# A change to a kernel

A Trainium2 kernel in raw Bass. Each change is traced through the code before it is run; then its result is given, and at the end why.

## The inputs

From the reference program:

~~~python
D_MODEL = 1024
BATCH = 1
SEQ = 256
DEPTH = 2
CHUNK = 64
DN_HEADS = 8
DN_DK = 128
DN_DV = 128
DN_WIDTH = DN_HEADS * DN_DK
CONV_K = 4
SA_HEADS = 8
SA_HD = 128
SA_WIDTH = SA_HEADS * SA_HD
IDX_HEADS = 8
IDX_HD = 64
TOPK_MAX = 256
Q_BLOCK = 128
XA_HEADS = 4
XA_HD = 256
XA_WIDTH = XA_HEADS * XA_HD
N_MEM = 256
ROPE_THETA = 500000.0
ROPE_DIV = 4
D_FF = ((8 * D_MODEL // 3 + 255) // 256) * 256
N_BRANCH = 3
NORM_EPS = 1e-6
IN_SIZES = (DN_WIDTH, DN_WIDTH, DN_HEADS * DN_DV, DN_HEADS * DN_DV, DN_HEADS, DN_HEADS,
            SA_WIDTH, SA_WIDTH, SA_WIDTH, IDX_HEADS * IDX_HD, IDX_HD, IDX_HEADS,
            XA_WIDTH, N_BRANCH * D_MODEL)
N_IN = sum(IN_SIZES)
GRID_W = 64
CTX_LEN = 256
N_EVEN = (DEPTH + 1) // 2
N_ODD = DEPTH // 2
N_MOD = 6
EPS = 1e-6
ROPE_BASE = 10000.0
POOL_WINDOWS = (2, 4, 8, 16)
POOL_GROUP = D_MODEL // 16
POOL_WIDTH = POOL_GROUP * len(POOL_WINDOWS)
DIFF_HEAD_DIM = 64
DIFF_V_DIM = 2 * DIFF_HEAD_DIM
MLA_HEADS = D_MODEL // 128
def setup_inputs(seed=0):
    out = dict(first_inputs(seed))
    for name, value in second_inputs(seed + 1).items():
        if name != "x":
            out[name + "_2"] = value
    return out
def setup_inputs(seed=0):
    import zlib
    import numpy as np
    out = dict(_drawn_inputs(seed))
    spreads = {}
    factors = {'norm_mem': 5.749,
     'dn_norm': 3.416,
     'mod_b_2': 2.856,
     'pool_scale_2': 2.674,
     'q_norm_g_2': 5.73,
     'kv_norm_g_2': 4.273}
    for name, (base, spread) in spreads.items():
        noise = np.random.default_rng([zlib.crc32(name.encode()), seed]).standard_normal(out[name].shape)
        drawn = base * np.exp(spread * noise) if base else spread * noise
        out[name] = __import__('jax').numpy.asarray(drawn.astype(out[name].dtype))
    for name, factor in factors.items():
        out[name] = (out[name] * factor).astype(out[name].dtype)
    return out
~~~

## The kernel

This version passes the check below. Parts that the changes do not touch are left out, as marked.

~~~python
import math
from contextlib import ExitStack
import numpy as np
import concourse.bass as bass
from concourse import mybir
F32 = mybir.dt.float32
I32 = mybir.dt.int32
F32R = mybir.dt.float32r
ACT = mybir.ActivationFunctionType
ALU = mybir.AluOpType
AXX = mybir.AxisListType.X
P = 128
D = 1024
KT = D // P
T = 256
NP2 = T // P
DEPTH = 2
CHUNK = 64
NCH = T // CHUNK
DNH = 8
SAH = 8
XAH = 4
TOPK = T // 4
F_HID = 2816
FT = F_HID // P
NE = 8
DH = 6
MH = 8
EPS = 1e-6
NEG = -1e30
TAKEN = -3e38
RING = 6
BANKS = 8
MODS = 6 * KT
RAW = 8
RAW_STEPS = 3
HOOKS = 8
DN = 33
SA = 28
CONV_AT = tuple(q for q in range(13, 36) if q % 5 != 4)
MOD_COLS = 256
MOD_GROUPS = MODS // 2
MODS_ALONE = 12
MIXED = 36
mixed_at = lambda i: 3 * (i // 2) + i % 2
ROPE_AT = ((0, 1, 2), (3, 4, 5), (6, 7, 8), (9, 10))
SLAB = KT * P
TWO_PI_PARTS = (6.28125, 0.0019350051879882812, 3.019916e-07)
ROUND = 12582912.0
LAM_INIT = 0.8 - 0.6 * math.exp(0.0)
ROWS = (256, 256, 194, 128, 102, 86, 74, 66)
ROWS_AT = tuple(sum(ROWS[:r]) for r in range(NE + 1))
assert all(n >= min(T, 2 * T // (r + 1)) for r, n in enumerate(ROWS))
TILES = tuple((r, j, ROWS_AT[r] + P * j, min(P, ROWS[r] - P * j)) for r in range(NE) for j in range((ROWS[r] + P - 1) // P))
# ... lines 55 to 60 stand in the diff
    for out_row, in_row, sign in pairs:
        r[in_row, out_row] = sign
    return r
def make_consts():
    i = np.arange(P)
    same = (i[:, None] // CHUNK) == (i[None, :] // CHUNK)
    c = {}
    c["ident"] = np.eye(P, dtype=np.float32)
    c["ones"] = np.ones((P, P), np.float32)
    c["upto"] = ((i[:, None] <= i[None, :]) & same).astype(np.float32)
    c["after"] = ((i[:, None] > i[None, :]) & same).astype(np.float32)
    for n in range(2):
        c[f"chunk{n}"] = np.repeat((i // CHUNK == n).astype(np.float32)[:, None], P, 1)
    c["strict"] = ((i[:, None] > i[None, :]) & same).astype(np.float32)
    c["incl"] = ((i[:, None] <= i[None, :]) & same).astype(np.float32)
    for k in range(6):
        b = 1 << k
        c[f"merge{k}"] = ((i[:, None] // (2 * b) == i[None, :] // (2 * b))
                          & (i[:, None] % (2 * b) >= b) & (i[None, :] % (2 * b) < b)).astype(np.float32)
    c["rot_sa"] = rotation([(r, r + 16, -1.0) for r in range(16)] + [(r + 16, r, 1.0) for r in range(16)])
    ri = rotation([(b + r, b + r + 8, -1.0) for b in (0, 64) for r in range(8)]
                  + [(b + r + 8, b + r, 1.0) for b in (0, 64) for r in range(8)])
    c["rot_ix"] = ri
    dup = np.zeros((P, P), np.float32)
    for m in range(P):
        dup[m % 64, m] = 1.0
    c["dup"] = dup
    duprot = np.zeros((P, P), np.float32)
    for m in range(P):
        duprot[:64, m] = ri[:64, m % 64]
    c["dup_rot"] = duprot
    invf = np.zeros((P, 2), np.float32)
    for r in range(32):
        invf[r, 0] = 500000.0 ** (-((r % 16) * 2.0 / 32))
    for r in range(P):
        if r % 64 < 16:
            invf[r, 1] = 500000.0 ** (-(((r % 64) % 8) * 2.0 / 16))
    c["invf"] = invf
    adm = np.zeros((P, P + 2 * P), np.float32)
    for p in range(2):
        key = np.arange(P * (p + 1)) // CHUNK
        query = (P * p + i) // CHUNK
        adm[:, P * p:P * p + P * (p + 1)] = np.where(key[None, :] <= query[:, None], 0.0, NEG)
    c["admit"] = adm
    c["before"] = (i[:, None] < i[None, :]).astype(np.float32)
    c["count1"] = np.repeat(np.arange(1, T + 1, dtype=np.float32)[None], P, 0)
    c["slot1"] = np.stack([i + 1, i + 1 + P], axis=1).astype(np.float32)
    e = np.arange(NE)
    c["lower"] = np.repeat((e[None, :] < e[:, None]).astype(np.float32).reshape(1, -1), P, 0)
    c["expert"] = np.repeat(e[None].astype(np.float32), P, 0)
    c["expert_slab"] = np.repeat((EXPERT_SLABS * e[None]).astype(np.float32), P, 0)
    c["tie"] = np.repeat((NE - 1 - e[None]).astype(np.float32), P, 0)
    return c
def pack(parts):
    at, off = {}, 0
    for name, a in parts.items():
        at[name] = (off, a.shape[1])
        off += a.shape[1]
    return np.ascontiguousarray(np.concatenate(list(parts.values()), axis=1)), at
def make_consts_2():
    i, t = np.arange(P), np.arange(T)
    rot = rotation([(b + h + r, b + h + r + 16, -1.0) for b in (0, 64) for h in (0, 32) for r in range(16)]
                   + [(b + h + r + 16, b + h + r, 1.0) for b in (0, 64) for h in (0, 32) for r in range(16)])
    row, col = (t // 64).astype(np.float32), (t % 64).astype(np.float32)
    inv = (np.float32(10000.0) ** (-np.arange(16, dtype=np.float32) / 16)).astype(np.float32)
    ang = np.zeros((P, T), np.float32)
    for r in range(P):
        ang[r] = (row if r % 64 < 32 else col) * inv[r % 16]
    count = np.zeros((P, 2, T), np.float32)
    for r in range(P):
        for s in range(2):
            w = (2, 4, 8, 16)[2 * s + r // 64]
            count[r, s] = 1.0 / (np.clip(t + w // 2, 0, T) - np.clip(t - w // 2, 0, T))
    return rot, np.concatenate([np.cos(ang), np.sin(ang), count.reshape(P, 2 * T)], axis=1).astype(np.float32)
CONSTS, CAT = pack(make_consts())
ROT_AX, TABLES_2 = make_consts_2()
VEC_WIDTHS = dict(norm_mix=16, norm_mem=16, norm_ffn=16, norm_final=8, dn_norm=2, conv=192, b_gate=48,
                  a_log=16, dt_bias=16, cond=16, norm1=16, norm2=16, mod_b=96, pool_scale=2, lam=4,
                  q_norm=4, kv_norm=2, final_2=8, router=64)
VAT, _o = {}, 0
# ... lines 141 to 148 left out
        self.banks = [ctx.enter_context(nc.psum_tensor(f"bank{b}", [P, 512], F32)) for b in range(BANKS)]
    def sem(self, stage):
        if stage not in self.sems:
            self.sems[stage] = self.ctx.enter_context(self.nc.semaphore(stage))
            self.counted[stage] = 0
        return self.sems[stage]
# ... lines 155 to 173 left out
        self.c, self.eng, self.name = counts, eng, name
        self.latest = None
    def count(self, stage=None, tag=None, by=1):
        stage = stage or f"{self.name}_step"
        n = self.c.advance(stage, by)
        if tag is not None:
            self.c.found[(stage, tag)] = n
        self.latest = (stage, n)
        return self.c.sem(stage), by
# ... lines 183 to 186 left out
    def last(self):
        stage, n = self.latest
        return self.c.sem(stage), n
# ... lines 190 to 208 left out
    def add(self, name, source, n, width=SLAB, first=0, split=False):
        self.phases[name] = (source, self.total, n, width, first)
        self.total += n
        if split:
            self.split[name] = self.split_total
            self.split_total += n
# ... lines 215 to 217 left out
def load_experts(sync, stream, ring, c, slab_of):
    source, g0, _, _, _ = stream.phases["moe"]
    sync.wait_ge(*c.at("experts_ranked", "all"))
    for r in range(NE):
        at = sync.value_load(slab_of[0:1, r:r + 1], min_val=0, max_val=EXPERT_SLABS * (NE - 1))
# ... lines 223 to 313 left out
        last = te.c.nc.tensor.matmul(ps[:, 0:cols], k["ones"], squares[:, i, 0:cols],
                                     start=i == 0, stop=i == tiles - 1)
# ... lines 316 to 326 left out
def norm_vector(ve, tag, src, gain, root, out, tiles, cols, streams=None):
# ... lines 328 to 348 left out
    ve.c.nc.vector.scalar_tensor_tensor(out=low[:, i, :], in0=src[:, i, :], scalar=gain[:, i:i + 1], in1=high[:, i, :],
                                        op0=ALU.mult, op1=ALU.subtract).then_inc(*ve.count("raw_split", (tag, i)))
def normed_tiles(ve, tag, src, gain, root, hn):
    for i in range(KT):
        ve.c.nc.vector.scalar_tensor_tensor(out=hn[:, i, :], in0=src[:, i, :], scalar=gain[:, i:i + 1], in1=root,
                                            op0=ALU.mult, op1=ALU.mult).then_inc(*ve.count("normed_tile", (tag, i)))
# ... lines 355 to 361 left out
        last = ve.c.nc.vector.tensor_tensor(low[:, i, :], hn[:, i, :], high[:, i, :], ALU.subtract)
# ... lines 363 to 368 left out
        last = te.c.nc.tensor.matmul(ps[:, 0:cols], k["ones"], squares[:, i, 0:cols], start=i == 0, stop=i == tiles - 1)
# ... lines 370 to 389 left out
        last = sc.c.nc.scalar.activation(squares[:, 2 * j:2 * j + 2, :], src[:, 2 * j:2 * j + 2, :], ACT.Square)
    last.then_inc(*sc.count("squared", tag))
def scaled_tiles(ve, tag, src, gain, root, out, first=0, end=KT):
    for i in range(first, end):
        ve.c.nc.vector.scalar_tensor_tensor(out=out[:, i, :], in0=src[:, i, :], scalar=gain[:, i:i + 1], in1=root,
                                            op0=ALU.mult, op1=ALU.mult).then_inc(*ve.count("normed_tile", (tag, i)))
# ... lines 396 to 399 left out
def shifted_low(ve, tag, normed, shift, high, low, first=0, end=KT):
    for i in range(first, end):
        ve.eng.wait_ge(*ve.c.at("shifted", (tag, i)))
        ve.c.nc.vector.scalar_tensor_tensor(out=low[:, i, :], in0=normed[:, i, :], scalar=shift[:, i:i + 1], in1=high[:, i, :],
                                            op0=ALU.add, op1=ALU.subtract).then_inc(*ve.count("shift_split", (tag, i)))
# ... lines 405 to 430 left out
def att_tensor(te, k, tag, units, P_of, PT_of, ident, beside=None):
    nc = te.c.nc
    n = len(units)
    def logits(u):
        x = units[u]
        for b, bank in enumerate(x["logits"]):
            te.eng.wait_ge(*te.take((tag, "logits", u, b)))
            ps = te.bank
            for col, width, pairs in bank:
                for j, (lhsT, rhs) in enumerate(pairs):
                    last = nc.tensor.matmul(ps[:, col:col + width], lhsT, rhs, start=j == 0,
                                            stop=j == len(pairs) - 1)
# ... lines 443 to 452 left out
    def out(u):
# ... lines 454 to 457 left out
        for col, pairs in x["out"](PT_of(u)):
            for j, (lhsT, rhs) in enumerate(pairs):
                last = nc.tensor.matmul(ps[:, col:col + P], lhsT, rhs, start=j == 0, stop=j == len(pairs) - 1)
# ... lines 461 to 471 left out
def att_vector(ve, tag, units, P_of, mx, sm, scale, combine=None, kept=None, beside=None, after=0):
# ... lines 473 to 507 left out
    def back(u):
# ... lines 509 to 515 left out
        if combine is not None:
            first, second = kept[:, u:u + 1], sm[:, u % ATT_BUF, 1:2]
# ... lines 518 to 537 left out
def att_scalar(sc, tag, units, P_of, PT_of, mx, sm, scale=None, beside=None, kept=None):
    nc = sc.c.nc
    n = len(units)
    def exps(u):
        x = units[u]
        sc.eng.wait_ge(*sc.c.at("maxed", (tag, u)))
        if x["mask"] is None:
# ... lines 545 to 547 left out
            for b, bank in enumerate(x["logits"]):
                ps = sc.c.bank((tag, "logits", u, b))[:, 0:512].rearrange("p (s k) -> p s k", s=len(bank))
                for i in range(len(bank)):
                    total = sm[:, u % ATT_BUF, at:at + 1] if kept is None or at else kept[:, u:u + 1]
# ... lines 552 to 583 left out
def rounded_tensor(te, stream, name, rounded):
# ... lines 585 to 588 left out
    def products(q, turn, pairs, ready=None, summed=None, used=True):
        slot, g = (s0 + q) % 3, g0 + q
        te.eng.wait_ge(c.sem(f"slab_done{g % RING}"), turn + (g // RING + 1))
        for out, kk, xh, xl, start, stop in pairs:
# ... lines 593 to 595 left out
            nc.tensor.matmul(out, wh, xh, start=start, stop=False, skip_group_check=True)
            nc.tensor.matmul(out, wl, xh, start=False, stop=False, skip_group_check=True)
            last = nc.tensor.matmul(out, wh, xl, start=False, stop=stop, skip_group_check=True)
# ... lines 599 to 631 left out
def split_gemm_tensor(te, stream, name, tag, rounded, x, cols=T, part=None, ready=None, tiles=KT):
    _, g0, n, _, _ = stream.phases[name]
    first, end = part or (0, n)
# ... lines 635 to 655 left out
def split_gemm_read(rd, stream, name, tag, read, copy_slab=None, part=None):
    _, g0, n, _, _ = stream.phases[name]
    first, end = part or (0, n)
# ... lines 659 to 688 left out
def ffn_tensor(te, stream, name, tag, rounded, x, hidden, steps, raw=None, ready=None, normed=None, between=None, hook=None):
# ... lines 690 to 694 left out
    def gate_up(q, turn, bank, x=x):
        for part in range(2):
            out = c.banks[bank][:, part * T:(part + 1) * T]
            products(q + part, turn, [(out, kk, x[0][:, kk, 0:T], x[1][:, kk, 0:T], kk == 0, kk == KT - 1)
                                      for kk in range(KT)], ready if q + part == 0 else None)
# ... lines 700 to 790 left out
def ffn_vector(ve, stream, name, tag, ring, rounded, silu, exact, hidden, tick, steps, raw=None, root=None, hook=None):
# ... lines 792 to 821 left out
    def period(f, turn):
        hidden_of(f, turn)
        for q in range(3 * f + 3, 3 * f + 6):
            rest_of_slab(q, turn)
    if raw:
        rest_of_slab(3, 0)
        raw("root")
        scaled_gate(0)
        rest_of_slab(4, 0)
        hidden_of(0, 0)
        rest_of_slab(5, 0)
        raw("split")
        for q in range(6, 8):
            rest_of_slab(q, 0)
        scaled_gate(1)
        rest_of_slab(8, 0)
        hidden_of(1, 0)
        scaled_gate(2)
        for f in range(2, HOOKS if hook else 4):
            period(f, 0)
            if hook:
                hook(f)
    else:
        for f in range(HOOKS):
            period(f, 0)
            hook(f)
    n = HOOKS if hook else 4
    with ve.eng.Fori(0, (steps - 2 - n) // 2) as turn:
        period(n, turn)
        period(n + 1, turn)
    period(steps - 2, 0)
    hidden_of(steps - 1, 0)
    c.advance("weighed", 3 * steps)
    c.advance("hidden_ready", steps)
    ve.latest = ("hidden_ready", h0 + steps)
    ve.eng.wait_ge(*ve.last())
    for b in (4, 5):
        nc.vector.memset(tick[:, b:b + 1], 0.0).then_inc(*ve.emptied((tag, "ffn", b)))
def tiles_of(r):
    return [(n, j, at, rows) for n, (rank, j, at, rows) in enumerate(TILES) if rank == r]
def expert_slab(r, n, s, down):
    if down:
        return r * EXPERT_SLABS + (EXPERT_SLABS - 2 if n == MOE_CHUNKS - 1 else 8 + 6 * n) + s
    return r * EXPERT_SLABS + (s if n == 0 else 6 * n - 2 + s)
def expert_loop(eng, body):
    body(0, 0)
    with eng.Fori(0, (MOE_CHUNKS - 3) // 2) as turn:
        body(1, turn)
        body(2, turn)
    body(MOE_CHUNKS - 2, 0)
def experts_tensor(te, stream, rounded, picked, acted, hid, rows_out, spots, ident):
    _, g0, _, _, _ = stream.phases["moe"]
    s0 = stream.split["moe"]
    nc, c = te.c.nc, te.c
    mm = nc.tensor.matmul
    high, low = rounded
    for b in range(BANKS):
        te.eng.wait_ge(*te.take(("moe", b), bank=b))
    def slab(q, turn):
        te.eng.wait_ge(c.sem(f"slab_done{(g0 + q) % RING}"), turn * 2 + ((g0 + q) // RING + 1))
        return (s0 + q) % 3
    def gate_up(r, n, turn):
        for s in range(4):
            slot = slab(expert_slab(r, n, s, False), turn)
            for _, j, at, rows in tiles_of(r):
                out = c.banks[4 + 2 * ((r + n) % 2) + j][0:rows, :]
                for kk in range(2):
                    i = 2 * s + kk
                    wh, wl = high[:, slot, 512 * kk:512 * (kk + 1)], low[:, slot, 512 * kk:512 * (kk + 1)]
                    xh, xl = picked[0][:, i, at:at + rows], picked[1][:, i, at:at + rows]
                    mm(out, xh, wh, start=i == 0, stop=False)
                    mm(out, xh, wl, start=False, stop=False)
                    last = mm(out, xl, wh, start=False, stop=i == KT - 1)
            last.then_inc(c.sem("split_used"), 1)
    def turned(r, n, turn):
        te.eng.wait_ge(c.sem("moe_hidden"), turn * 2 + (MOE_CHUNKS * r + n + 1))
        for _, j, at, rows in tiles_of(r):
            ps = c.banks[4 + 2 * ((r + n) % 2) + j]
            for f in range(2):
                last = nc.tensor.transpose(ps[:, f * P:f * P + rows], acted[0:rows, (r + n) % 2, j, f * P:(f + 1) * P], ident[0:rows, 0:rows])
# ... lines 902 to 908 stand in the diff
            for _, j, at, rows in tiles_of(r):
                hh, hl = (a[:, (r + n) % 2, j, f, 0:rows] for a in hid)
                for half in range(2):
                    out = c.banks[2 * j + half][0:rows, :]
                    wh, wl = high[:, slot, 512 * half:512 * (half + 1)], low[:, slot, 512 * half:512 * (half + 1)]
                    mm(out, hh, wh, start=n == 0 and f == 0, stop=False, skip_group_check=True)
                    mm(out, hh, wl, start=False, stop=False, skip_group_check=True)
                    last = mm(out, hl, wh, start=False, stop=n == MOE_CHUNKS - 1 and f == 1, skip_group_check=True)
            last.then_inc(c.sem("split_used"), 1)
    def scatter(r):
# ... lines 919 to 927 stand in the diff
        gate_up(r, 0, 0)
        if r:
            scatter(r - 1)
        def body(n, turn):
            turned(r, n, turn)
            gate_up(r, n + 1, turn)
            down(r, n, turn)
        expert_loop(te.eng, body)
        turned(r, MOE_CHUNKS - 1, 0)
        down(r, MOE_CHUNKS - 1, 0)
    scatter(NE - 1)
def experts_scalar(sc, stream, ring, high, acted, hid, rows_out, row_w):
    _, g0, _, _, _ = stream.phases["moe"]
    s0 = stream.split["moe"]
    nc, c = sc.c.nc, sc.c
    def copy_slab(q, turn):
        sc.eng.wait_ge(c.sem(f"slab_loaded{(g0 + q) % RING}"), (turn * 2 + ((g0 + q) // RING + 1)) * 16)
        sc.eng.wait_ge(c.sem("split_used"), turn * 12 + (s0 + q - 2))
        nc.scalar.activation(high[:, (s0 + q) % 3, :], ring[:, (g0 + q) % RING, :], ACT.Copy).then_inc(c.sem("high_ready"), 1)
    def silu_of(r, n, turn):
        sc.eng.wait_ge(c.sem("split_used"), turn * 12 + (s0 + expert_slab(r, n, 3, False) + 1))
        if MOE_CHUNKS * r + n >= 2:
            sc.eng.wait_ge(c.sem("moe_turned"), turn * 2 + (MOE_CHUNKS * r + n - 1))
        for _, j, at, rows in tiles_of(r):
            ps = c.banks[4 + 2 * ((r + n) % 2) + j]
            last = nc.scalar.activation(acted[0:rows, (r + n) % 2, j, :], ps[0:rows, 0:T], ACT.Silu)
        last.then_inc(c.sem("moe_silu"), 1)
    def hidden_high(r, n, turn):
        sc.eng.wait_ge(c.sem("moe_turned"), turn * 2 + (MOE_CHUNKS * r + n + 1))
        for _, j, at, rows in tiles_of(r):
            ps = c.banks[4 + 2 * ((r + n) % 2) + j][:, 0:T].rearrange("p (f n) -> p f n", f=2)
            last = nc.scalar.activation(hid[0][:, (r + n) % 2, j, :, 0:rows], ps[:, :, 0:rows], ACT.Copy)
        last.then_inc(c.sem("moe_high"), 1)
    def rows_high(r):
        sc.eng.wait_ge(c.sem("split_used"), s0 + (r + 1) * EXPERT_SLABS)
        if r:
            sc.eng.wait_ge(c.sem("moe_scattered"), 4 * r)
        for n, j, at, rows in tiles_of(r):
            for half in range(2):
                last = nc.scalar.activation(rows_out[0][0:rows, j, 512 * half:512 * (half + 1)], c.banks[2 * j + half][0:rows, :],
                                            ACT.Copy, scale=row_w[0:rows, n:n + 1])
        last.then_inc(c.sem("moe_rows_high"), 1)
    for r in range(NE):
        for s in range(4):
            if s == 2 and r:
                rows_high(r - 1)
            copy_slab(expert_slab(r, 0, s, False), 0)
        def body(n, turn):
            silu_of(r, n, turn)
            for s in range(3):
                copy_slab(expert_slab(r, n + 1, s, False), turn)
            hidden_high(r, n, turn)
            copy_slab(expert_slab(r, n + 1, 3, False), turn)
            for s in range(2):
                copy_slab(expert_slab(r, n, s, True), turn)
        expert_loop(sc.eng, body)
        silu_of(r, MOE_CHUNKS - 1, 0)
        for s in range(2):
            copy_slab(expert_slab(r, MOE_CHUNKS - 1, s, True), 0)
        hidden_high(r, MOE_CHUNKS - 1, 0)
    rows_high(NE - 1)
def experts_vector(ve, stream, ring, rounded, acted, hid, rows_out, row_w, add):
    _, g0, _, _, _ = stream.phases["moe"]
    s0 = stream.split["moe"]
    nc, c = ve.c.nc, ve.c
    high, low = rounded
    tt = nc.vector.tensor_tensor
    def rest_of_slab(q, turn):
        ve.eng.wait_ge(c.sem("high_ready"), turn * 12 + (s0 + q + 1))
        tt(low[:, (s0 + q) % 3, :], ring[:, (g0 + q) % RING, :], high[:, (s0 + q) % 3, :], ALU.subtract)\
            .then_inc(c.sem(f"slab_done{(g0 + q) % RING}"), 1)
    def hidden_of(r, n, turn):
        ve.eng.wait_ge(c.sem("moe_silu"), turn * 2 + (MOE_CHUNKS * r + n + 1))
        for _, j, at, rows in tiles_of(r):
            s = acted[0:rows, (r + n) % 2, j, :]
            last = tt(s, s, c.banks[4 + 2 * ((r + n) % 2) + j][0:rows, T:2 * T], ALU.mult)
        last.then_inc(c.sem("moe_hidden"), 1)
    def hidden_low(r, n, turn):
        ve.eng.wait_ge(c.sem("moe_high"), turn * 2 + (MOE_CHUNKS * r + n + 1))
        for _, j, at, rows in tiles_of(r):
            ps = c.banks[4 + 2 * ((r + n) % 2) + j][:, 0:T].rearrange("p (f n) -> p f n", f=2)
            hh, hl = (a[:, (r + n) % 2, j, :, 0:rows] for a in hid)
            last = tt(hl, ps[:, :, 0:rows], hh, ALU.subtract)
        last.then_inc(c.sem("moe_split"), 1)
    def rows_low(r):
        ve.eng.wait_ge(c.sem("moe_rows_high"), r + 1)
        for n, j, at, rows in tiles_of(r):
            for half in range(2):
                cols = slice(512 * half, 512 * (half + 1))
# ... lines 1017 to 1030 stand in the diff
            if s == 2 and r:
                rows_low(r - 1)
            rest_of_slab(expert_slab(r, 0, s, False), 0)
        def body(n, turn):
            hidden_of(r, n, turn)
# ... lines 1036 to 1042 stand in the diff
                rest_of_slab(expert_slab(r, n, s, True), turn)
        expert_loop(ve.eng, body)
        hidden_of(r, MOE_CHUNKS - 1, 0)
        for s in range(2):
            rest_of_slab(expert_slab(r, MOE_CHUNKS - 1, s, True), 0)
# ... lines 1048 to 1054 stand in the diff
    return a[:, bass.ds(i, 1), :].rearrange("p a t -> p (a t)")
def program(nc, dram, known):
    ctx = ExitStack()
    c = Counts(nc, ctx, known)
    with ctx:
        def sb(name, shape, dt=F32):
            return ctx.enter_context(nc.sbuf_tensor(name, shape, dt))
        ring = sb("ring", [P, RING, SLAB])
        consts = sb("consts", [P, CONSTS.shape[1]])
        vecs = sb("vecs", [P, VEC_W])
        x_at = -(-nc.sbuf_base // 32) * 32
        x = sb("x", [P, KT, T])
        hn_at = -(-nc.sbuf_base // 32) * 32
        hn = sb("hn", [P, KT, T])
        squares_at = -(-nc.sbuf_base // 32) * 32
        squares = sb("squares", [P, KT * T])
        root = sb("root", [P, 512])
        rope = sb("rope", [P, 4, T])
        small = sb("small", [P, 640])
        tick = sb("tick", [P, 8])
        mrow = sb("mrow", [4, 2, MOD_COLS])
        cond4 = sb("cond4", [P, KT, 4], F32R)
        fold4 = sb("fold4", [4, 2])
        eps = sb("eps", [P, 4])
        mods = sb("mods", [P, DEPTH, 48, 2])
        cond = sb("cond", [P, KT, 2])
        arena_at = nc.sbuf_base
        arena = sb("arena", [P, 33 * T + 28 * T + 8 * 2048 + 1536])
        A = arena[:, 0:33 * T].rearrange("p (k t) -> p k t", t=T)
        Bq = arena[:, 33 * T:61 * T].rearrange("p (k t) -> p k t", t=T)
        W = arena[:, 61 * T:]
        k = {n: consts[:, o:o + w] for n, (o, w) in CAT.items()}
        v = {n: vecs[:, o:o + w] for n, (o, w) in VAT.items()}
        def area(i, n=2048, off=0):
            return W[:, i * 2048 + off:i * 2048 + off + n]
        sq8 = squares[:, :].rearrange("p (k t) -> p k t", t=T)
        KB, KD, VB, M, X, Pl, Y, AT = [area(i).rearrange("p (a b) -> p a b", b=P) for i in range(8)]
        MK = squares[:, :].rearrange("p (a b) -> p a b", b=P)
        DEC, DECT, EGB = [area(8, 512, 512 * i) for i in range(3)]
        WT, UU = M, Pl
        states = [area(n, 1024).rearrange("p (h v) -> p h v", v=P) for n in (6, 0)]
        VN = area(6, 1024, 1024).rearrange("p (h v) -> p h v", v=P)
        conv = [area(n).rearrange("p (k t) -> p k t", t=T) for n in (6, 4, 5)]
        stok = small[:, 0:256].rearrange("p (a f) -> p a f", f=P)
        sm = lambda o, n: small[:, 256 + o:256 + o + n]
        beta, gneg, y0, y1, y2, gate = sm(0, 16), sm(16, 8), sm(24, 16), sm(40, 16), sm(56, 16), sm(72, 16)
        graw, gexp, bexp, iw = sm(88, 64), sm(152, 64), sm(216, 16), sm(232, 16)
        mx = sm(248, 6).rearrange("p (a b) -> p a b", b=2)
        smx = sm(254, 6).rearrange("p (a b) -> p a b", b=2)
        m8 = sm(264, 8)
        nrm = sm(272, 48)
        C = W[:, 0:24 * T].rearrange("p (k t) -> p k t", t=T)
        att_p = W[:, 6144:6144 + 3 * 1024].rearrange("p (r s k) -> p r s k", r=3, s=2)
        att_t = W[:, 9216:9216 + 3 * 512].rearrange("p (r k) -> p r k", r=3)
        vtok = W[:, 10752:12800].rearrange("p (a n) -> p a n", a=2)
        merged = W[:, 12800:14848].rearrange("p (k t) -> p k t", t=T)
        memn = area(4).rearrange("p (k t) -> p k t", t=T)
        ixk = W[:, 0:256]
        score = [A[:, 32, 0:P], W[:, 256:512]]
        relu = W[:, 512:1536].rearrange("p (r s k) -> p r s k", r=2, s=2)
        work = W[:, 1536:1792]
        negm = [A[:, 32, P:T], W[:, 1792:2048]]
        ropet = W[:, 16896:17920].rearrange("p (r s k) -> p r s k", r=2, s=2)
        def rounded(name, at, *shape):
            return nc.alloc_sbuf_tensor_at(name, [P, *shape], F32R, offset=arena_at + 4 * at)
        ffn_w = (rounded("ffn_w_high", 4096, 3, SLAB), rounded("ffn_w_low", 7168, 3, SLAB))
        w_at = 61 * T
        first_w = (rounded("first_w_high", w_at + 2048, 3, SLAB), rounded("first_w_low", w_at + 5120, 3, SLAB))
        first_x = (rounded("first_x_high", w_at, KT, T), rounded("first_x_low", w_at + 14336, KT, T))
        raw_x = (rounded("raw_x_high", 4096, KT, T), rounded("raw_x_low", 6144, KT, T))
        mix_hidden = (rounded("mix_hidden_high", 16384, 2, T), rounded("mix_hidden_low", 16896, 2, T))
        mix_ffn_x = (rounded("mix_ffn_x_high", 12288, KT, T), rounded("mix_ffn_x_low", 14336, KT, T))
        root_mix, root_mem = root[:, 0:T], root[:, T:2 * T]
        mem_w = (rounded("mem_w_high", 0, 3, SLAB), rounded("mem_w_low", 3072, 3, SLAB))
        mem_x = (rounded("mem_x_high", w_at + 14848, KT, T), rounded("mem_x_low", w_at + 12800, KT, T))
        branch_x = [(rounded("delta_high", 12544 - 2048, KT, T), rounded("delta_low", 24 * T, KT, T)),
                    (rounded("sparse_high", w_at + 8192, KT, T), rounded("sparse_low", 49 * T, KT, T)),
                    (rounded("memory_high", w_at + 10240, KT, T), rounded("memory_low", w_at, KT, T))]
        even_w = (rounded("even_w_high", 23808, 3, SLAB), rounded("even_w_low", 26880, 3, SLAB))
        even_x = (rounded("even_x_high", 8192, KT, 2 * T), rounded("even_x_low", 4096, KT, 2 * T))
# ... lines 1135 to 1173 left out
        n_rows = ROWS_AT[NE]
        xtok = (placed("xtok_high", x_at, 2, D), placed("xtok_low", squares_at, 2, D))
        rows_out = (placed("rows_high", x_at, 2, D), placed("rows_low", squares_at, 2, D))
# ... lines 1177 to 1180 left out
        spots = rounded("spots", moe_at + 6144, len(TILES), T)
# ... lines 1182 to 1185 left out
        grid = scr[:, 0:128].rearrange("p (a e j) -> p a e j", a=2, e=NE)
        grid_eq = scr[:, 128:256].rearrange("p (a e j) -> p a e j", a=2, e=NE)
        spread5 = scr[:, 256:576].rearrange("p (v r e) -> p v r e", v=5, r=NE)
        keys8 = scr[:, 576:640].rearrange("p (e j) -> p e j", e=NE)
        hot = scr[:, 640:704].rearrange("p (r e) -> p r e", r=NE)
        kept = arena[:, act_at + 1024:act_at + 1024 + 256]
        five, ranked = kept[:, 0:40].rearrange("p (v e) -> p v e", v=5), kept[:, 40:80].rearrange("p (v r) -> p v r", v=5)
        chosen, key, rank_of = kept[:, 80:96], kept[:, 96:104], kept[:, 104:112]
        row_w = kept[:, 112:112 + len(TILES)]
        slab_of = kept[:, 128:136].bitcast(I32)
        w_pair = rounded("w_pair", act_at + 1024 + 256, 2, NE, 2)
# ... lines 1197 to 1257 left out
        stream.add("moe", dram["moe"], EXPERT_SLABS * NE, split=True)
# ... lines 1259 to 1317 left out
        def _(pe):
# ... lines 1319 to 1359 left out
            for l in range(DEPTH):
                dn_slabs = lambda *part, **more: split_gemm_tensor(te, stream, f"dn{l}", l, first_w, part=part, **more)
# ... lines 1362 to 1375 left out
                sa_slabs = lambda *part: split_gemm_tensor(te, stream, f"sa{l}", l, first_w, first_x, part=part)
# ... lines 1377 to 1488 left out
                for ch in range(NCH):
# ... lines 1490 to 1507 left out
                    for h in range(DNH):
                        mm(o_bank[:, h * 64:(h + 1) * 64], S[:, h, :], A[:, h, ch * 64:(ch + 1) * 64], start=h == 0, stop=False, skip_group_check=True)
# ... lines 1510 to 1521 left out
                    for h in range(DNH):
                        last = mm(o_bank[:, h * 64:(h + 1) * 64], VN[rows, h, :], AT[rows, 8 * p + h, rows], start=False, stop=h == DNH - 1, skip_group_check=True)
# ... lines 1524 to 1551 left out
                split_gemm_tensor(te, stream, f"mem{l}", l, mem_w, mem_x, part=(0, 2), ready=lambda kk: c.at("raw_split", (("mem", l), kk)))
                mean_tensor(te, k, ("mem", l), sq8, KT, T, 6)
                split_gemm_tensor(te, stream, f"mem{l}", l, mem_w, mem_x, part=(2, 16))
# ... lines 1555 to 1708 left out
            split_gemm_tensor(te, stream, "odd_out", 0, out_w, latent_x, part=(0, 3), ready=lambda kk: c.at("out_split", KT + kk))
            pe.wait_ge(*te.take("o2", bank=6))
            mean_bank = te.bank
            for i in range(KT):
                if i + 3 < KT:
                    split_gemm_tensor(te, stream, "odd_out", 0, out_w, latent_x, part=(i + 3, i + 4))
# ... lines 1715 to 1741 left out
            for n, (c0, c1) in enumerate(GATHERS):
# ... lines 1743 to 1747 left out
                for i in range(KT):
                    for part in range(2):
                        pe.wait_ge(*te.take(("gather", n, i, part)))
                        ps = te.bank
                        for p in range(NP2):
                            last = mm(ps[:, 0:c1 - c0], xtok[part][:, p, i * P:(i + 1) * P], dispatch[:, p, c0:c1], start=p == 0, stop=p == 1)
                        last.then_inc(*te.filled(("gather", n, i, part)))
# ... lines 1755 to 1768 left out
            experts_tensor(te, stream, moe_w, picked, acted, hid, rows_out, spots, ident)
            norm_tensor(te, k, "last", sq2, KT, T)
        @block.scalar
        def _(act):
# ... lines 1773 to 2065 left out
            att_scalar(sc, "diff", diff_units(), lambda u: att_p2[:, u % 3], lambda u: att_t2[:, u % 3], mx2, smx2, 64 ** -0.5,
                       beside_heads, kept=first_sums)
# ... lines 2068 to 2192 left out
            experts_scalar(sc, stream, ring, moe_w[0], acted, hid, rows_out, row_w)
# ... lines 2194 to 2196 left out
        def _(dve):
# ... lines 2198 to 2224 left out
            def angles(i):
# ... lines 2226 to 2237 left out
                for part in TWO_PI_PARTS:
                    dve.wait_ge(*ve.last())
                    stt(out=ang, in0=n, scalar=-part, in1=ang, op0=ALU.mult, op1=ALU.add).then_inc(*ve.count())
# ... lines 2241 to 2698 left out
            att_vector(ve, "diff", diff_units(), lambda u: att_p2[:, u % 3], mx2, smx2, 64 ** -0.5, combine=lamb[:, 4:5], kept=first_sums,
# ... lines 2700 to 2855 left out
            this, that = lg.unsqueeze(3).to_broadcast([P, 2, NE, NE]), lg.unsqueeze(2).to_broadcast([P, 2, NE, NE])
# ... lines 2857 to 2859 left out
            lower = k["lower"].rearrange("p (e j) -> p e j", e=NE).unsqueeze(1).to_broadcast([P, 2, NE, NE])
# ... lines 2861 to 2889 left out
            tt(keys8, key.unsqueeze(2).to_broadcast([P, NE, NE]), key.unsqueeze(1).to_broadcast([P, NE, NE]), ALU.is_lt).then_inc(*ve.count())
# ... lines 2891 to 2893 left out
            tt(hot, rank_of.unsqueeze(1).to_broadcast([P, NE, NE]), k["expert"].unsqueeze(2).to_broadcast([P, NE, NE]), ALU.is_equal).then_inc(*ve.count())
            dve.wait_ge(*ve.last())
            for n in range(5):
                ins = tt(spread5[:, n], five[:, n:n + 1, :].to_broadcast([P, NE, NE]), hot, ALU.mult)
# ... lines 2898 to 2902 left out
            for part in range(2):
                for r in range(NE) if part else range(2):
                    if part and r < 2:
# ... lines 2906 to 2908 left out
                if part:
# ... lines 2910 to 2912 left out
                ins.then_inc(*ve.count("dispatched", part))
# ... lines 2914 to 2921 left out
            for n, (r, j, at, rows) in enumerate(TILES):
                dve.wait_ge(*c.full(("spread", r // 2)))
                ps = c.bank(("spread", r // 2))
                ins = ts(spots[0:rows, n, :], ps[0:rows, T * (r % 2):T * (r % 2) + T], k["slot1"][0:rows, j:j + 1], None, ALU.is_equal)
                if r % 2 and (n + 1 == len(TILES) or TILES[n + 1][0] != r):
                    ins.then_inc(*ve.emptied(("spread", r // 2)))
            experts_vector(ve, stream, ring, moe_w, acted, hid, rows_out, row_w, lambda n, ps: gated_add(1, 5, n, ps, (0,)))
# ... lines 2929 to 2933 left out
def slabs(w, rows=None):
# ... lines 2935 to 2940 left out
def lay_out(i):
# ... lines 2942 to 2946 left out
    for l in range(DEPTH):
        w = np.asarray(i["w_in"])[l]
        part = [w[:, at[n]:at[n + 1]] for n in range(len(sizes))]
        dq, dk, dv, dz, db, da, sq, sk, sv, iq, ik, iw, xq, gl = part
# ... lines 2951 to 2967 left out
    rows = lambda a: np.broadcast_to(np.asarray(a).reshape(1, -1), (P, 16))
# ... lines 2969 to 2981 left out
    out["moe"] = np.concatenate([expert_slabs(gate[e], up[e], down[e]) for e in range(NE)])
# ... lines 2983 to 2992 left out
    vec = dict(
# ... lines 2994 to 2997 left out
        router=second("router_w")[0].reshape(KT, P, NE).transpose(1, 0, 2).reshape(P, 64),
# ... lines 2999 to 3040 left out
~~~

## The check

Each version is built for the chip and then run in the instruction-level simulator with its race detector on. The run must end, and the outputs must be finite and agree with the reference within bounds. A version can fail by a data race, a semaphore race, a deadlock, NaN or inf, wrong values, a read of memory that it has not written, or a refusal by the build. The simulator fills memory that was never written with NaN and refuses most reads of bytes that still belong to an earlier tile.

## Change 1, to the kernel above

~~~diff
--- before.py
+++ after.py
@@ -55,6 +55,8 @@
 TILE_AT = tuple(next(n for n, x in enumerate(TILES) if x[0] == r) for r in range(NE))
 MOE_CHUNKS = FT // 2
 EXPERT_SLABS = 3 * FT
+KEPT_FROM = 2
+KEPT_BANKS = (2, 3, 5, 7)
 GATHERS = ((0, 512), (512, 1024), (1024, ROWS_AT[NE]))
 def rotation(pairs):
     r = np.zeros((P, P), np.float32)
@@ -902,7 +904,7 @@
         last.then_inc(c.sem("moe_turned"), 1)
     def down(r, n, turn):
         te.eng.wait_ge(c.sem("moe_split"), turn * 2 + (MOE_CHUNKS * r + n + 1))
-        if n == 0 and r:
+        if n == 0 and 0 < r <= KEPT_FROM:
             te.eng.wait_ge(c.sem("moe_added"), r)
         for f in range(2):
             slot = slab(expert_slab(r, n, f, True), turn)
@@ -919,9 +921,11 @@
         te.eng.wait_ge(c.sem("moe_rows"), r + 1)
         pairs = [(part, n, j, rows) for n, j, at, rows in tiles_of(r) for part in range(2)]
         for i in range(KT):
-            out = c.banks[i // 2][:, T * (i % 2):T * (i % 2 + 1)]
+            kept = r >= KEPT_FROM
+            out = c.banks[KEPT_BANKS[i // 2] if kept else i // 2][:, T * (i % 2):T * (i % 2 + 1)]
             for m, (part, n, j, rows) in enumerate(pairs):
-                last = mm(out, rows_out[part][0:rows, j, i * P:(i + 1) * P], spots[0:rows, n, :], start=m == 0, stop=m == len(pairs) - 1)
+                last = mm(out, rows_out[part][0:rows, j, i * P:(i + 1) * P], spots[0:rows, n, :], start=m == 0 and not kept,
+                          stop=m == len(pairs) - 1 and (not kept or r == NE - 1), skip_group_check=True)
             if i % 2:
                 last.then_inc(c.sem("moe_scattered"), 1)
     for r in range(NE):
@@ -1017,14 +1021,18 @@
                 last = nc.vector.scalar_tensor_tensor(out=rows_out[1][0:rows, j, cols], in0=c.banks[2 * j + half][0:rows, :],
                                                       scalar=row_w[0:rows, n:n + 1], in1=rows_out[0][0:rows, j, cols],
                                                       op0=ALU.mult, op1=ALU.subtract)
+        if r == KEPT_FROM:
+            ve.eng.wait_ge(*ve.last())
+            for b in KEPT_BANKS:
+                last = nc.vector.memset(c.banks[b][:, :], 0.0)
         last.then_inc(c.sem("moe_rows"), 1)
     def added(r):
         if r:
-            ve.eng.wait_ge(c.sem("moe_added"), r)
+            ve.eng.wait_ge(c.sem("moe_added"), min(r, KEPT_FROM))
         for b in range(4):
             ve.eng.wait_ge(c.sem("moe_scattered"), 4 * r + b + 1)
             for i in range(2):
-                last = add(2 * b + i, c.banks[b][:, T * i:T * (i + 1)])
+                last = add(2 * b + i, c.banks[KEPT_BANKS[b] if r >= KEPT_FROM else b][:, T * i:T * (i + 1)])
         last.then_inc(c.sem("moe_added"), 1)
     for r in range(NE):
         for s in range(4):
@@ -1036,7 +1044,7 @@
             for s in range(3):
                 rest_of_slab(expert_slab(r, n + 1, s, False), turn)
             hidden_low(r, n, turn)
-            if n == 0 and r:
+            if n == 0 and 0 < r <= KEPT_FROM:
                 added(r - 1)
             rest_of_slab(expert_slab(r, n + 1, 3, False), turn)
             for s in range(2):
@@ -1048,7 +1056,7 @@
         hidden_low(r, MOE_CHUNKS - 1, 0)
     rows_low(NE - 1)
     added(NE - 1)
-    ve.eng.wait_ge(c.sem("moe_added"), NE)
+    ve.eng.wait_ge(c.sem("moe_added"), KEPT_FROM + 1)
     for b in range(BANKS):
         last = nc.vector.memset(c.banks[b][:, 0:2], 0.0).then_inc(*ve.emptied(("moe", b)))
 def tile_of(a, i):
~~~

### Trace

1. The diff in order.
 - Constants: `KEPT_FROM = 2`, `KEPT_BANKS = (2, 3, 5, 7)`.
 - `down`: the PE wait on `moe_added` shrinks to r = 1, 2.
 - `scatter`: for r >= 2 the output moves to banks 2, 3, 5, 7, `start` is always False, `stop` comes only at r = 7, and `skip_group_check=True` is set.
 - `rows_low`: at r = 2, a wait on `ve.last()` and four full-bank memsets; the `moe_rows` increment moves to the last memset.
 - `added`: wait value `min(r, KEPT_FROM)`, banks mapped through `KEPT_BANKS`.
 - Vector body: `added(r - 1)` only for r = 1, 2.
 - Tail: the final wait is `moe_added` >= 3.

2. Which banks are free? `ROWS` is 256, 256, 194, 128, 102, 86, 74, 66, so `TILES` has j = 0 and 1 for r = 0, 1, 2 and only j = 0 for r >= 3. `gate_up` writes bank `4 + 2 * ((r + n) % 2) + j`: banks 4 and 6 for j = 0, banks 5 and 7 for j = 1. `down` writes `2 * j + half`: banks 0 and 1 for j = 0, banks 2 and 3 for j = 1. From r = 3 on, nothing in the expert loop except the scatters touches 2, 3, 5 or 7. The set is exact.

3. Do the memsets collide with late work of r = 2? `MOE_CHUNKS` is 11.
 - Bank 5's last use is chunk n = 10 ((2 + 10) % 2 = 0); bank 7's is n = 9.
 - `turned(2, 10)` on PE raises `moe_turned`, `hidden_high(2, 10)` on ScalarE waits for it and raises `moe_high`, and `hidden_low(2, 10)` on VectorE waits for that before reading bank 5. `rows_low(2)` is issued later on the same VectorE queue.
 - Banks 2 and 3: `rows_high(2)` waits `split_used >= s0 + 99`, after all of `down(2, ..)`; it raises `moe_rows_high` to 3, which `rows_low(2)` awaits.
 - PE meanwhile runs `gate_up(3, 0)` into bank 6 only.
 PE and ScalarE are therefore ordered before the memsets by semaphores.

4. The nearest neighbour on VectorE: the last two `scalar_tensor_tensor` of `rows_low(2)` read banks 2 and 3, and the memset of bank 2 follows. Does `ve.eng.wait_ge(*ve.last())` fence them? Neither those instructions nor any printed line of `experts_vector` calls `ve.count`, so `latest` names some earlier increment. The wait is already attainable and cannot hang, but it does not cover these reads. What remains is write-after-read on one engine. The Trainium skill's VectorE page states a strict FIFO queue and that the next op starts only after the pipeline empties. Its warning concerns read-after-write, where a later read sees stale data; here the later instruction writes and the earlier one has taken its inputs. The memset reads nothing. A held or unheld start makes no difference to a finished read. This closes for the hardware, with some doubt left over how strictly the detector treats one engine's own order.

5. Does `moe_rows` on the last memset still cover the `rows_out[1]` writes? The old code already covered several tiles through `last`, and VectorE works its queue in order. At r = 2 the third increment comes after the fourth memset, and `scatter(2)` waits `moe_rows >= 3`. So PE meets zeroed banks and finished rows.

6. Accumulation without `start`. For r = 2, two tiles times two parts give 4 matmuls per i; for r = 3 to 7, one tile gives 2. All have `start=False`. Could stale written bits spoil the sums? The PSUM page says a matmul without the first flag adds where the bit is set and overwrites where it is clear; it names a VectorE memset to 0.0 with no first flag as a sound idiom on trn2. Set bit: 0 + product. Clear bit: product, then bit set. Both halves of a bank (columns 0:256 and 256:512) are zeroed by the [:, :] memset, and no later `start=True` lands in these banks, since `gate_up` starts only in 4 and 6 and `down` only in 0 and 1. Sums through r = 7 survive.

7. Removed waits. `down(3, 0)` no longer waits on `moe_added`. Who protects banks 0 and 1? PE runs `scatter(2)` before it, and that waits `moe_rows >= 3`, after both the ScalarE and VectorE reads of those banks. For `down(7, 0)` the wait is `moe_rows >= 7` in `scatter(6)`. For r = 1 and 2 the old scatter still uses banks 0 to 3, and the waits for 1 and 2 stay; `down(2, 0)` waits 2, after `added(1)`. No bank is overwritten early.

8. `rows_out` reuse: `rows_high(r)` waits `moe_scattered >= 4 * r`. `scatter` still increments four times per r, so `rows_high(3)` waits 12, reached after `scatter(2)`. `rows_low` follows `rows_high`, so part 1 is protected too.

9. Counting `moe_added`: `added(0)` inside r = 1 gives 1; `added(1)` inside r = 2 gives 2; the tail calls `added(7)`, which waits `min(7, 2)` = 2, then gives 3. The final wait is 3. Inside `added(7)`, `moe_scattered` is awaited at 29, 30, 31, 32, the exact values as banks 2, 3, 5, 7 finish. PE may be writing the next bank while VectorE reads the previous one, which are different banks. The old wait values 3 to 7 are gone from both engines, so no waiter is left unserved. No cycle appears: `scatter(7)` needs only `moe_rows` 8, raised by `rows_low(7)` before `added(7)`.

10. Values: previously each rank was added through `gated_add` separately; now ranks 2 to 7 are summed in fp32 first and added once. As a gated sum this is linear; the body of `gated_add` is left out, and its call is unchanged with [P, 256] operands. `added(7)` reads all eight tiles: b = 0 to 3, i = 0, 1 give tiles 0 to 7, matching `KEPT_BANKS[i // 2]` and column `T * (i % 2)` in `scatter`.

11. Legality: an F32 VectorE memset into PSUM is allowed, 512 columns fit one bank, and the 256-column matmul outputs stay inside one bank. `skip_group_check=True` with `start=False` is already used in `down`. The build has nothing new to refuse.

12. Weighing: banks, counts and zeroing agree on every trip. The riskiest new access is the memset of banks 2 and 3 right after VectorE reads them, with a fence that names an older count; VectorE's in-order queue closes it, and `te.eng.wait_ge(c.sem("moe_rows"), r + 1)` holds PE behind it. The forecast is a pass, the remaining risk being a race report there.

Verdict before the run: it passes the check (chance of passing: 80 in 100).

### Result

The version failed with a data race.

~~~text
RaceCondition: Single-core race (core 0)
WRITE(bank2) without proper synchronization with prior op READ(bank2) which is DVE instruction #3205, but this WRITE is only synchronized with DVE instructions through #3200.
Prior Instruction I-32249 : DVE TensorScalarPtr out=[dt.float32r@rows_low_101_set+1024:[[2048, 66], [1, 512]]] in=[dt.float32@bank2_set:[[512, 66], [1, 512]], dt.float32@arena_set+32789:[[33536, 66], [1, 1]], dt.float32r@rows_high_100_set+1024:[[2048, 66], [1, 512]]] op0=AluOpType.mult reverse0=False op1=AluOpType.subtract reverse1=False apply_transpose=False is_tensor_scalar_addr=False is_scalar_tensor_tensor=True is_tensor_tensor_scan=False negate_second_output=False 
Current Instruction I-32252 : DVE Memset wait:S[bank_read6]>=128 out=[dt.float32@bank2_set:[[512, 128], [1, 512]]] mode=Const constant=0 
~~~

## Trying a fix

Step 4 saw that the fence names an older count, but wrongly let VectorE's queue order stand in for completion. The prior instruction, DVE #3205 (I-32249), is the `scalar_tensor_tensor` of `rows_low(2)` for j = 1, half = 0: `ROWS[2]` - 128 = 66 rows read from bank 2. The current one, I-32252, is the first added `memset`; its `wait:S[bank_read6]>=128` comes from `ve.last()` and covers DVE only through #3200. The reads carry no `ve.count`, so the added `ve.eng.wait_ge(*ve.last())` cannot name them. The last read, from bank 3, is equally unfenced. A repair can put a fresh increment on that last read, before the wait; this also covers the earlier VectorE reads of banks 5 and 7.

~~~diff
--- before.py
+++ after.py
@@ -1023,4 +1023,5 @@
                                                       op0=ALU.mult, op1=ALU.subtract)
         if r == KEPT_FROM:
+            last.then_inc(*ve.count())
             ve.eng.wait_ge(*ve.last())
             for b in KEPT_BANKS:
~~~

The last read of `rows_low(2)` now raises VectorE's own step count, and `ve.last()` names exactly that value, so all four memsets follow every earlier VectorE read. `rows_low(2)` is called at r = 3, s = 2, outside any `Fori`, so the increment happens once. `moe_rows` still rises once, on the last memset. The remaining risk is a second fault in the kept sums or in left-out lines such as `gated_add`; a pass is likely. Chance of passing: 87 in 100.

The patched version passed the check.

The run confirms that the memsets now wait for the last of the four reads, and that the kept sums stay correct; the patched version was not run on a chip. The patch cures the fault: the added order is the one that was missing. It keeps the whole change and gives up only the freedom to start the first memset before those reads finish. The try credits the reach through #3200 to the wait on `bank_read6`, which the message does not say. Counted back from #3205 with one instruction per printed call, #3200 is the last instruction of `hidden_low(2, 10)`; it raises `moe_split`, and that order reaches the memset through the wait on `moe_rows_high`.

## Why change 1 failed

The rule, from the message, is that a VectorE write is not ordered after an earlier VectorE read by queue order; a wait or an explicit drain must cover it. Before the change the next writer of banks 2 and 3 was TensorE in `scatter`, behind `moe_rows`.

Harm on a chip is not settled: the VectorE page says an op that is not held starts earlier, but its measured stale cases are read-after-write.

The trace in hindsight. Step 4 went wrong. It found the stale wait ("it does not cover these reads") and then closed it with "write-after-read on one engine". It relied, with some stated doubt, on the checker accepting queue order and on "the next op starts only after the pipeline empties". It set aside the same page's warning that an op that is not held starts earlier with "A held or unheld start makes no difference to a finished read", which takes for granted that the read has finished. The strict FIFO that it credits to the VectorE page stands on the PSUM and TensorE pages. An added wait that waits for nothing new was itself the sign that an order was needed which the code did not supply.

Step 12 repeated the closure. Step 3 misjudged one number: `EXPERT_SLABS` is 3 * 22 = 66, so `rows_high(2)` waits `s0 + 198`, not `s0 + 99`. Its conclusion for banks 5 and 7 holds, and by semaphores rather than by queue order: `moe_split`, then `split_used`, then `moe_rows_high`.

To carry over. When a change adds a write on VectorE to memory that VectorE has read earlier, check that a wait between them names an increment carried by that read or by something ordered after it, or that an explicit VectorE drain stands between them; `ve.last()` covers only the last counted instruction and those before it.
